# A change to a kernel

A Trainium2 kernel in Tile. Each change is traced through the code before it is run; then its result is given, and at the end why.

## The inputs

From the reference program:

~~~python
D_MODEL = 1024
BATCH = 1
SEQ = 128
DEPTH = 1
DEC_BATCH = 1
DEC_SEQ = 1024
PAST_LEN = 128
GRID_W = 64
D_MIX = D_MODEL
WA = D_MIX // 2
HEAD_A = 64
HA = WA // HEAD_A
WB = D_MIX - WA
HB = 8
BW = WB // HB
R_W = 64
R_A = 64
R_G = 128
D_FF = 2816
CONV_B = 4
CONV_B_LEFT = 2
CONV_F = 3
CONV_F_LEFT = 1
LRU_C = 8.0
N_DIR = 2
EPS = 1e-6
LNX_EPS = 64e-5
KK_EPS = 1e-12
DECAY_SCALE = 0.6065306597126334
P_IN = 3 * WA + R_W + R_A + R_G + 2 * WB
SPLITS = (WA, 2 * WA, 3 * WA, 3 * WA + R_W, 3 * WA + R_W + R_A, 3 * WA + R_W + R_A + R_G,
          3 * WA + R_W + R_A + R_G + WB)
kernel_name = 'hybrid_rwkv7_rglru_prefix_diffusion_step'
~~~

The reference program's inputs, by name, type and shape:

~~~text
x_prompt: float32 [1, 128, 1024]
x_sample: float32 [1, 1024, 1024]
state_rwkv: float32 [1, 1, 2, 8, 64, 64]
state_lru: float32 [1, 1, 2, 512]
c: float32 [1, 1024]
c_ctx: float32 [1024]
ln1_g: float32 [1, 1024]
w_mod: float32 [1, 1024, 6144]
b_mod: float32 [1, 6144]
w_in: float32 [1, 1024, 2816]
rw_w0: float32 [1, 2, 512]
rw_w_up: float32 [1, 2, 64, 512]
rw_a0: float32 [1, 2, 512]
rw_a_up: float32 [1, 2, 64, 512]
rw_g_up: float32 [1, 128, 512]
rw_k_k: float32 [1, 512]
rw_k_a: float32 [1, 512]
rw_r_k: float32 [1, 8, 64]
rw_lnx_g: float32 [1, 512]
rw_lnx_b: float32 [1, 512]
lru_conv_w: float32 [1, 4, 512]
lru_conv_b: float32 [1, 512]
lru_ga_w: float32 [1, 2, 8, 64, 64]
lru_ga_b: float32 [1, 2, 512]
lru_gx_w: float32 [1, 2, 8, 64, 64]
lru_gx_b: float32 [1, 2, 512]
lru_lam: float32 [1, 2, 512]
w_out: float32 [1, 1024, 1024]
ln2_g: float32 [1, 1024]
w_up: float32 [1, 1024, 5632]
ffn_conv_w: float32 [1, 3, 5632]
ffn_conv_b: float32 [1, 5632]
w_down: float32 [1, 2816, 1024]
lnf_g: float32 [1024]
~~~

## The kernel

This version passes the check below. Parts that the changes do not touch are left out, as marked.

~~~python
from contextlib import ExitStack
import concourse.bass as bass
import concourse.tile as tile
from concourse import mybir
from concourse._compat import with_exitstack
F32 = mybir.dt.float32
F32R = mybir.dt.float32r
I32 = mybir.dt.int32
AF = mybir.ActivationFunctionType
OP = mybir.AluOpType
AX = mybir.AxisListType.X
PSUM = bass.MemoryType.PSUM
DRAM = bass.MemoryType.DRAM
DS = 0.6065306597126334
NT = 9
TL = 1024
T = 1152
D = 1024
SPAN = ((0, 384), (384, 768), (768, 1152))
LA = 74
NT4, NAB4, NAG, NP, NL4, NC2 = 2, 4, 10, 1, 6, 6
PK, PX, PU = 4, 2, 4
RA, RL, RI, RK = 4, 1, 3, 2
def beside_all(*gens):
    st = [[g, float(n), 0] for g, n in gens]
    while st:
        s = min(st, key=lambda e: e[2] / e[1])
        try:
            next(s[0])
            s[2] += 1
            yield
        except StopIteration:
            st.remove(s)
def run_all(*gens):
    for _ in beside_all(*gens):
        pass
def seq(*gens):
    for g in gens:
        yield from g
# ... lines 40 to 50 left out
):
    nc = tc.nc
    V, A, G, PE = nc.vector, nc.scalar, nc.gpsimd, nc.tensor
    load = nc.sync.dma_start
    spill = nc.sync.dma_start
    spill_a = nc.scalar.dma_start
    cp = ctx.enter_context(tc.tile_pool(name="const", bufs=1))
    dp = ctx.enter_context(tc.tile_pool(name="dram", bufs=1, space=DRAM))
    psum = {}
    ps_pool = ctx.enter_context(tc.tile_pool(name="ps", bufs=1, space=PSUM))
    def deal(**m):
        psum.clear()
        psum.update({n: [list(b), 0] for n, b in m.items()})
    def bank(name):
        st = psum[name]
        i = st[0][st[1] % len(st[0])]
        st[1] += 1
        return ps_pool.tile([128, 512], F32, name=name, tag=f"b{i}", bufs=1)
    def mm(out, lhsT, rhs, start=True, stop=True):
        PE.matmul(out, lhsT, rhs, start=start, stop=stop, skip_group_check=True)
    def mm3(out, l, r, start=True, stop=True):
        mm(out, l[0], r[0], start, False)
        mm(out, l[0], r[1], False, False)
        mm(out, l[1], r[0], False, stop)
    def r32(ap):
        return ap.bitcast(F32R)
    def round_hi(eng, hi, src):
        if eng is A:
            A.activation(hi, src, AF.Copy)
        else:
            eng.tensor_scalar(hi, src, 1.0, 0.0, op0=OP.mult, op1=OP.add)
    def rest_lo(eng, lo, src, hi):
        eng.tensor_tensor(lo, src, hi.bitcast(F32), op=OP.subtract)
    def vhalf(n, d):
        return n if d == 0 else 1 - n
    def half(i):
        return slice(64 * i, 64 * i + 64)
    def const(name, *shape):
        return cp.tile(list(shape), F32, name=name)
    def rstd(pool, ss, n, inv, eps, name):
        w = pool.tile([128, 4, n], F32, name=name, tag=f"rstd{n}", bufs=2)
        V.tensor_scalar(w[:, 0], ss, inv, eps, op0=OP.mult, op1=OP.add)
        A.activation(w[:, 1], w[:, 0], AF.Sqrt)
        V.reciprocal(w[:, 1], w[:, 1])
        V.tensor_tensor(w[:, 2], w[:, 1], w[:, 1], op=OP.mult)
        V.scalar_tensor_tensor(w[:, 2], w[:, 2], -0.5, w[:, 0], op0=OP.mult, op1=OP.mult)
        V.scalar_tensor_tensor(w[:, 3], w[:, 2], 1.5, w[:, 1], op0=OP.add, op1=OP.mult)
        return w[:, 3]
    def x_rows(i):
        return ins["x_prompt"][0] if i == 0 else ins["x_sample"][0, (i - 1) * 128:i * 128, :]
# ... lines 101 to 103 left out
    r_d = dp.tile([4, 128, T], F32, name="r_d")
    k_d = dp.tile([4, 128, T], F32, name="k_d")
    kk_d = dp.tile([4, 128, T], F32, name="kk_d")
    g_d = dp.tile([4, 128, T], F32, name="g_d")
    y_d = dp.tile([8, 128, T], F32, name="y_d")
    v_d = dp.tile([NT, 128, 4, 2, 128], F32, name="v_d")
    x1_d = dp.tile([NT, 128, D], F32, name="x1_d")
    act_d = dp.tile([22, 2, 128, T // 2], F32, name="act_d")
    ge_d = dp.tile([4, 128, T], F32, name="ge_d")
    xa_d = dp.tile([NT, 128, D], F32, name="xa_d")
    o_d = dp.tile([4, 4, 128, 256], F32, name="o_d")
    s_d = dp.tile([4, 128, 256], F32, name="s_d")
    kb_d = dp.tile([4, NT, 128, 2, 2, 256], F32, name="kb_d")
    tt_d = dp.tile([4, 128, NT, 256], F32, name="tt_d")
    ph = ExitStack()
    stage = ExitStack()
    pc_pool = stage.enter_context(tc.tile_pool(name="pc", bufs=1))
    pr = ph.enter_context(tc.tile_pool(name="pr", bufs=1, side="right"))
    def t4(name="t4", dt=F32):
        return pr.tile([128, T], dt, name=name, tag="t4", bufs=NT4)
    def c2(name="c2", dt=F32):
        return pr.tile([128, 512], dt, name=name, tag="c2", bufs=NC2)
    deal(pv=(2,), nm=(0, 1, 5, 6, 7), md=(2, 3, 4), mm=(0, 1), uk=(2,), ab=(3, 4), dg=(5, 6), iv=(7,))
    s1 = ph.enter_context(tc.tile_pool(name="s1", bufs=1, side="right"))
    abs_ = ExitStack()
    abp = abs_.enter_context(tc.tile_pool(name="ab", bufs=1, side="right"))
    def constp(name, *shape, dt=F32):
        return abp.tile(list(shape), dt, name=name)
    def ab4(name):
        return abp.tile([128, D], F32, name=name, tag="ab4", bufs=NAB4)
    def ag(name):
        return abp.tile([128, 512], F32, name=name, tag="ag", bufs=NAG)
# ... lines 136 to 138 left out
    abi = abi_.enter_context(tc.tile_pool(name="abi", bufs=1))
    def iv(name, tag, bufs=1):
        return abi.tile([128, D], F32, name=name, tag=tag, bufs=bufs)
    def x8(name, dt=F32):
        return s1.tile([128, 2, D], dt, name=name, tag="x8", bufs=2)
    ci = pr.tile([128, 128], I32, name="ci", tag="iota", bufs=2)
    G.iota(ci, pattern=[[1, 128]], base=0, channel_multiplier=-1)
    ident = const("ident", 128, 128)
    V.tensor_scalar(ident, ci, 0.0, None, op0=OP.is_equal)
    crow = c2("crow")[0:16, 0:128]
    load(crow[0:8, :], ins["c_ctx"].rearrange("(k p) -> k p", p=128))
# ... lines 150 to 155 left out
    ROWS = [("b_mod", 48), ("ln1_g", 8), ("ln2_g", 8), ("rw_k_k", 4), ("rw_k_a", 4), ("rw_r_k", 4), ("rw_a0", 8),
            ("rw_w0", 8), ("lru_ga_b", 8), ("lru_gx_b", 8), ("lru_lam", 8), ("state_lru", 8)]
    ROWS2 = [("lru_conv_w", 16), ("lru_conv_b", 4), ("ffn_conv_b", 44)]
    def flat(name):
        a = ins[name]
        names = " ".join("abcdef"[:len(a.shape)])
        return a.rearrange(f"{names} -> ({names})").rearrange("(k p) -> k p", p=128)
    pqs = [nc.scalar, nc.gpsimd]
    pqi = [0]
    def prow():
        pqi[0] += 1
        return pqs[pqi[0] % len(pqs)].dma_start
# ... lines 168 to 194 left out
    pt = bank("md")
    PE.transpose(pt[:, 0:16], crow, ident[0:16, 0:16])
    silx = const("silx", 128, 46)
    V.memset(silx, 0.0)
# ... lines 199 to 201 left out
    V.tensor_scalar(sig, sig, 0.5, 0.5, op0=OP.mult, op1=OP.add)
# ... lines 203 to 205 left out
    for q in range(4):
        V.tensor_copy(qsel[32 * q:32 * q + 32, :], ident[32 * q:32 * q + 32, 32 * q:32 * q + 2])
    pt = bank("md")
    PE.transpose(pt[:, 0:nA], packA[0:nA, :], ident[0:nA, 0:nA])
    PE.transpose(pt[:, 128:128 + nB], packB[0:nB, :], ident[0:nB, 0:nB])
    PE.transpose(pt[:, 256:384], packC, ident)
    colA = const("colA", 128, nA)
    colB = const("colB", 128, nB)
# ... lines 214 to 218 left out
    def col(name, i, n=1):
        o = off[name] + i
        return colA[:, o:o + n]
    def colb(name, i, n=1):
        o = off[name] + i
        return colB[:, o:o + n]
    def scaled(name, src, n, mul, add=0.0):
        t = const(name, 128, n)
        V.tensor_scalar(t, src, mul, add, op0=OP.mult, op1=OP.add)
        return t
# ... lines 229 to 235 left out
    rkh = scaled("rkh", col("rw_r_k", 0, 4), 4, 0.5)
    V.tensor_tensor(rkc, rkh.unsqueeze(2).to_broadcast([128, 4, 2]),
                    hsel.unsqueeze(1).to_broadcast([128, 4, 2]), op=OP.mult)
    modc = const("modc", 128, 48, 2)
    def mod_part(ps, cs, k, w, start):
        q = 32 * (k % 4)
        mm(ps[q:q + 32, cs], silx[:, 2 * k:2 * k + 32], w, start and k < 4, k >= 4)
    def mod_cols(idx, row, n):
        pc = bank("md")
        for m in range(n):
            mm(pc[:, 2 * m:2 * m + 2], row[:, 128 * m:128 * m + 128], qsel)
        pv = pc[:, 0:n * 2].rearrange("p (m j) -> p m j", m=n)
        V.tensor_tensor(modc[:, idx:idx + n, :], pv, col("b_mod", idx, n).unsqueeze(2).to_broadcast([128, n, 2]),
                        op=OP.add)
    A1 = const("A1", 128, 8, 2)
    A2 = const("A2", 128, 8, 2)
    def mod_scale(dst, i, sc_idx, gname):
        V.scalar_tensor_tensor(dst[:, i:i + 2, :], modc[:, sc_idx + i:sc_idx + i + 2, :], 1.0,
                               col(gname, i, 2).unsqueeze(2).to_broadcast([128, 2, 2]), op0=OP.add, op1=OP.mult)
    def pair_rows(name, dt, tag="hl"):
        return s1.tile([128, 2, T], dt, name=name, tag=tag, bufs=4)
# ... lines 257 to 259 left out
    def hilo(k, c):
        return h_hi[k // 2][:, k % 2, c], h_lo[k // 2][:, k % 2, c]
# ... lines 262 to 275 left out
    def win_load(m):
        raw = [s1.tile([128, 512], F32, name="win", tag="xr", bufs=2) for i in range(2)]
        for i, t in enumerate(raw):
            load(t.rearrange("p (k c) -> p k c", k=4), w_in[:, 4 * i:4 * i + 4, 128 * m:128 * m + 128])
        return raw
    EARLY = range(3)
    SEQ = "x0 t0 x1 g0 t1 x2 g1 t2 x3 g2 t3 p g3".split()
    ORDER = [12, 4, 0, 5, 1, 8, 6, 2, 9, 7, 3, 10, 11, *[18 + q for q in EARLY]]
    ORDER += [{"g": 18, "x": 14, "p": 13}[e[0]] + int(e[1:] or 0) for e in SEQ if e[0] in "xp" or e[0] == "g" and int(e[1]) not in EARLY]
    win_raw, win_q = {}, {}
    def mod_room(n):
        b, j = n // 2, n % 2
        if j == 0:
            t = pair_rows("wmod", F32, "hh").rearrange("p k t -> p (k t)")[:, 0:2048]
        elif b < 2:
            t = x8("wmod").rearrange("p i c -> p (i c)")
        elif b == 2:
            t = abi.tile([128, 32, 64], F32, name="wmod", tag="TT", bufs=1).rearrange("p u t -> p (u t)")
        else:
            return [ag("wmod").rearrange("p (k c) -> p k c", k=2) for _ in range(4)]
        return [t.rearrange("p (k c) -> p k c", k=8)]
# ... lines 297 to 305 left out
    def mod_mm(n):
        ps, nk = bank("md"), 8 // len(wmods[n])
        for k in range(8):
            mod_part(ps, slice(0, 256), k, wmods[n][k // nk][:, k % nk, :], True)
        return ps
# ... lines 311 to 350 left out
    def low_rank(f):
        raw = c2("lr")
        hi = abp.tile([128, 512], F32R, name="lr_hi", tag="lr_hi", bufs=1)
        lo = abp.tile([128, 256], F32R, name="lr_lo", tag="lr_lo", bufs=1)
# ... lines 355 to 363 left out
        def product(out, i, d, x_s, cols):
            mm(out, hi[:, 256 * i + 128 * d:256 * i + 128 * d + 128], x_s[:, cols], True, False)
            mm(out, lo[half(i), 128 * d:128 * d + 128], x_s[half(i), cols], False, True)
        return product
    pc_f = [pc_pool.tile([128, 2, 18], F32, name=f"pc{f}") for f in range(4)]
    bon_f = [pc_pool.tile([128, 18], F32, name=f"bon{f}") for f in range(4)]
    dsX = abi.tile([128, 512], F32, name="dsX")
    offX = abi.tile([128, 512], F32, name="offX")
    def cols2(dst, src, lhs, b):
        W = src.shape[-1]
        ps = bank(b)
        mm(ps[0:2, 0:W], lhs, src)
        row = c2("row")
        A.activation(row[0:2, 0:W], ps[0:2, 0:W], AF.Copy)
        yield
        ps = bank(b)
        for t in range(W // 128):
            PE.transpose(ps[:, 2 * t:2 * t + 2], row[0:2, 128 * t:128 * t + 128], ident[0:2, 0:2])
        V.tensor_copy(dst, ps[:, 0:W // 64])
        yield
    def inverse(ds, off_, nu, done):
        X = iv("X", "X").rearrange("p (t s) -> p t s", s=32)
        V.transpose(X, ds.rearrange("p (u t) -> p t u", t=32))
        G.affine_select(X, X, pattern=[[1, 32], [-1, 32]], compare_op=OP.is_gt, fill=0.0, base=0, channel_multiplier=0)
# ... lines 388 to 400 left out
        TT_ = abi.tile([128, 32, 64], F32, name="TT", tag="TT", bufs=1)
        V.transpose(TT_[:, :, 32:64].rearrange("p u t -> p t u"), X)
        yield
        for u0 in range(0, nu, 16):
            TT = TT_[:, u0:u0 + 16, :]
            a2 = abi.tile([128, 512], F32, name="a2", tag="a2", bufs=1)
# ... lines 407 to 431 left out
    def unit_keys(f, k):
        nsq = abp.tile([128, 18], F32, name="nsq", tag="nsq", bufs=2)
# ... lines 434 to 449 left out
    def stage_ab(f):
        low = low_rank(f)
        ds, off_ = ab4("ds"), iv("off", "off", 2)
        class Group:
            def __init__(self, d, tg, sl, data):
                self.d, self.sl, (self.r, self.k, self.kk) = d, sl, data
                self.gi = 3 - tg if d and tg else tg
                self.nx = 8 if tg else 2
                self.W = 64 * self.nx
            def view(self, ap, rev):
                a = ap.rearrange("p (j n t) -> p j n t", n=2, t=64)
                if self.d == 1:
                    a = a[:, ::-1, ::-1, ::-1] if rev else a[:, ::-1, ::-1, :]
                return a
            def slots(self, ap, vh):
                a = ap.rearrange("p (j n) c t -> p j (n c) t", n=2)
                return a[:, :, 0::3, :] if vh == (self.d == 0) else a[:, :, 1:3, :]
            def rates(self):
                W, d, c = self.W, self.d, 4 * self.d + f
                self.b1, self.s = ag("b1")[:, 0:W], ag("s")[:, 0:W]
                ps = bank("ab")
                low(ps[:, 0:W], 1, d, xa_s, self.sl)
                A.activation(self.b1, ps[:, 0:W], AF.Tanh, scale=-0.5, bias=na0h[:, c:c + 1])
                ps = bank("ab")
                low(ps[:, 0:W], 0, d, xw_s, self.sl)
                A.activation(self.s if d == 0 else self.s[:, ::-1], ps[:, 0:W], AF.Tanh, scale=0.5, bias=w0h[:, c:c + 1])
            def keys(self):
                W, b1, s = self.W, self.b1, self.s
                self.kd = ag("kd")[:, 0:W]
                G.tensor_scalar(s, s, 0.5, 0.5, op0=OP.mult, op1=OP.add)
                G.tensor_scalar(self.kd, b1, nka[:, f:f + 1], oka[:, f:f + 1], op0=OP.mult, op1=OP.add)
                V.scalar_tensor_tensor(b1, b1, -1.0, self.kk, op0=OP.add, op1=OP.mult)
                G.tensor_tensor(self.kd, self.kd, self.k, op=OP.mult)
                V.tensor_tensor_scan(s, keep[:, 0:W], s, 0.0, op0=OP.mult, op1=OP.add)
            def powers(self):
                nx, W, d = self.nx, self.W, self.d
                self.P = abp.tile([128, 8, 65], F32, name="P", tag="P", bufs=NP)[:, 0:nx]
                G.memset(self.P[:, :, 0:1], 1.0)
                A.activation(self.P[:, :, 1:65], self.s.rearrange("p (x t) -> p x t", t=64), AF.Exp, scale=-DS)
                A.activation(self.s, self.s, AF.Exp, scale=DS, bias=ln_half)
            def scaled_keys(self):
# ... lines 491 to 494 left out
                KR, BK = self.KR, self.BK = [a.rearrange("p (x c t) -> p x c t", c=2, t=64) for a in kb]
# ... lines 496 to 527 left out
        def bonus(g0, g1, t0):
            G.tensor_tensor(g0.kd, g0.kd, g1.kd, op=OP.add)
            G.tensor_tensor(g0.kd, g0.kd, g0.r, op=OP.mult)
            yield
            yield from cols2(bon_f[f][:, 2 * t0:2 * t0 + g0.W // 64], g0.kd, rkc[:, f, :], "ab")
# ... lines 533 to 562 left out
        def done(u0, TT):
            j = 1 + u0 // 4
            spill_a(tt_d[f, :, j:j + 4, :].rearrange("p j c -> p (j c)"), TT.rearrange("p u t -> p (u t)"))
        bg_i.push(inverse(ds, off_, 32, done))
    def inverse_ctx():
        ds = iv("ds", "off", 2)
        G.memset(ds[:, 512:1024], 0.0)
        A.activation(ds[:, 0:512], dsX, AF.Copy)
        def done(u0, TT):
            spill_a(tt_d[:, :, 0, :].rearrange("f p c -> p f c"), TT.rearrange("p (f u) t -> p f (u t)", f=4))
        yield from inverse(ds, offX, 16, done)
    def win_parts(raw):
        w = x8("winp", F32R)
        hi, lo = w[:, 0], w[:, 1]
        for i, t in enumerate(raw):
            c = slice(512 * i, 512 * i + 512)
            round_hi(G, hi[:, c], t)
            rest_lo(V, lo[:, c], t, hi[:, c])
        return [a.rearrange("p (k c) -> p k c", k=8) for a in (hi, lo)]
    def wtile(m):
        i = ORDER.index(m)
        for a, q in enumerate(ORDER[i:i + 3]):
            if q not in win_raw:
                win_raw[q] = win_load(q)
            if a < 2 and q not in win_q:
                win_q[q] = win_parts(win_raw[q])
        return win_q[m]
    def proj(w, a, b):
        ps = bank("mm")
        for k in range(8):
            mm3(ps[:, 0:b - a], (w[0][:, k, :], w[1][:, k, :]), hilo(k, slice(a, b)), k == 0, k == 7)
            if k % PK == PK - 1 and k < 7:
                yield None
        yield ps
# ... lines 597 to 618 left out
        G.tensor_scalar(sg, sg, 0.5, 0.5, op0=OP.mult, op1=OP.add)
# ... lines 620 to 627 left out
    def p_gate(sh, sl, gh, gl):
        for f in range(4):
            cs = slice(128 * f, 128 * f + 128)
            gt = t4("gt")
            for a, b in SPAN:
                ps = bank("lg")
                mm3(ps[:, 0:b - a], (gh[:, cs], gl[:, cs]), (sh[:, a:b], sl[:, a:b]))
                A.activation(gt[:, a:b], ps[:, 0:b - a], AF.Copy)
                yield
            spill(g_d[f], gt)
    def p_k(f):
        w = wtile(4 + f)
        k = t4("k")
        for a, b in SPAN:
            for ps in proj(w, a, b):
                if ps is None:
                    yield
            A.activation(k[:, a:b], ps[:, 0:b - a], AF.Copy)
            yield
        spill_a(k_d[f], k)
        bg_k.push(unit_keys(f, k))
    def p_r(f):
        w = wtile(f)
        for a, b in SPAN:
            for ps in proj(w, a, b):
                if ps is None:
                    yield
            r = c2("r")[:, 0:b - a]
            A.activation(r, ps[:, 0:b - a], AF.Copy)
            spill_a(r_d[f][:, a:b], r)
            yield
        bg_k.finish()
        bg_a.push(stage_ab(f))
# ... lines 661 to 684 left out
    def taps(ps, dst, a, b, wcol, sh):
        parts = [(0, 128, 128), (128, b, 64)] if a == 0 else [(0, b - a, 64)]
        for c0, c1, n in parts:
            pv = ps[:, c0:c1].rearrange("p (r t) -> p r t", t=n)
            dv = dst[:, c0:c1].rearrange("p (r t) -> p r t", t=n)
            o = slice(max(0, -sh), n - max(0, sh))
            i = slice(max(0, sh), n - max(0, -sh))
            V.scalar_tensor_tensor(dv[:, :, o], pv[:, :, i], wcol, dv[:, :, o], op0=OP.mult, op1=OP.add)
    lru = [Box() for _ in range(4)]
    def lru_w(q):
        gr = lru[q].gr = c2("gw")
        gw = gr.rearrange("p (d g c) -> p d g c", d=2, g=2)
        G.memset(gw, 0.0)
        for gi, nm in ((0, "lru_ga_w"), (1, "lru_gx_w")):
            for e in range(2):
                load(gw[half(e), :, gi, half(e)], ins[nm][0].rearrange("d h i j -> h i d j")[2 * q + e])
    def lru_x(q):
        w = wtile(14 + q)
        L = lru[q]
# ... lines 704 to 714 left out
    def lru_gates(q):
        L = lru[q]
        L.th = [[l4("th"), l4("th")] for d in range(2)]
# ... lines 718 to 721 left out
        for a, b in SPAN:
# ... lines 723 to 726 left out
            for d in range(2):
                c = 4 * d + q
                for gi in range(2):
                    ps = bank("lg")
                    mm3(ps[:, 0:b - a], (gwh[:, d, gi, :], gwl[:, d, gi, :]), (xh, xl))
                    A.activation(L.th[d][gi][:, a:b], ps[:, 0:b - a], AF.Tanh, scale=0.5,
                                 bias=(gab if gi == 0 else gxb)[:, c:c + 1])
        L.scan = bg_l.push(lru_scan(q))
    def lru_scan(q):
        L = lru[q]
# ... lines 737 to 765 left out
        G.tensor_tensor(L.th[0][1], L.th[0][1], L.th[1][1], op=OP.add)
        yield
    def p_g(q):
        w = wtile(18 + q)
        for a, b in SPAN:
            for ps in proj(w, a, b):
                if ps is None:
                    yield
            ge = c2("gelu")[:, 0:384]
            A.activation(ge, ps[:, 0:b - a], AF.Gelu_apprx_tanh)
            spill_a(ge_d[q][:, a:b], ge)
            yield
    def lru_g(q):
        L = lru[q]
        if q not in EARLY:
            yield from p_g(q)
        bg_l.finish(L.scan)
        h = L.th[0][1]
        for a, b in SPAN:
            ge = c2("gelu")[:, 0:384]
            load(ge, ge_d[q][:, a:b])
            V.tensor_tensor(h[:, a:b], h[:, a:b], ge, op=OP.mult)
            yield
        spill(y_d[4 + q], h)
    class Background:
        def __init__(self):
            self.q, self.done = [], set()
        def push(self, g):
            self.q.append(g)
            return g
        def step(self):
            if not self.q:
                return False
            try:
                next(self.q[0])
            except StopIteration:
                self.done.add(id(self.q.pop(0)))
            return True
        def finish(self, g=None):
            while self.q and (g is None or id(g) not in self.done):
                self.step()
    bg_a, bg_l, bg_i, bg_k, bg_p = [Background() for _ in range(5)]
    def beside(gens, *rates):
        credit = [0.0] * 4
        for g in gens:
            for _ in g:
                for i, (b, rate) in enumerate(zip((bg_a, bg_l, bg_i, bg_k), rates)):
                    credit[i] += rate
                    while credit[i] >= 1.0:
                        credit[i] -= 1.0
                        b.step()
                yield
    def drive(g):
        for _ in g:
            pass
# ... lines 821 to 824 left out
    lp = ph.enter_context(tc.tile_pool(name="lp", bufs=1, side="right"))
    bg_i.finish()
    abi_.close()
    deal(mm=(0, 1), lg=(0, 1), pa=(2,), ya=(3,), ca=(4,), yb=(5,), cb=(6,), pb=(7,))
    def rest_of_projection():
        gens = {"x": lru_x, "t": lru_gates, "g": lru_g, "p": p_xg}
        yield from beside([gens[e[0]](*[int(c) for c in e[1:]]) for e in SEQ], 0, RL, 0)
        while bg_l.step():
            yield
        ps = bank("lg")
        PE.transpose(ps[0:8, 0:128], lru_fin, ident)
        lo_ = c2("lru_o")[0:8, 0:128]
        V.tensor_copy(lo_, ps[0:8, 0:128])
        spill(new_lru.rearrange("a b d (q p) -> (a b d q) p", p=128), lo_)
    rs = ExitStack()
    rp = rs.enter_context(tc.tile_pool(name="rp", bufs=1))
    def l4(name, dt=F32):
        return lp.tile([128, T], dt, name=name, tag="l4", bufs=NL4)
    ca = pr.tile([128, 128], I32, name="ca", tag="iota", bufs=2)
    cb = pr.tile([128, 128], I32, name="cb", tag="iota", bufs=2)
    G.iota(ca, pattern=[[0, 2], [1, 64]], base=0, channel_multiplier=-1)
    G.iota(cb, pattern=[[0, 2], [1, 64]], base=0, channel_multiplier=1)
    mask = rp.tile([128, 2, 2, 128], F32, name="mask")
    for h in range(2):
        r = half(h)
        for d in range(2):
            for n in range(2):
                s = vhalf(n, d)
                ck, cr_ = half(1 - s), half(s)
                V.tensor_scalar(mask[r, d, n, ck], ca[r, ck], -64.0 * h, None, op0=OP.is_gt)
                if d == 0:
                    V.tensor_scalar(mask[r, d, n, cr_], ca[r, cr_], -64.0 * h, None, op0=OP.is_ge)
                else:
                    V.tensor_scalar(mask[r, d, n, cr_], cb[r, cr_], 64.0 * h + 63.0, None, op0=OP.is_le)
    class Lane:
        def __init__(self, pool, k, out=None):
            self.out = out or pool
            self.pool, self.k, self.py, self.pc, self.pp = pool, k, "y" + k, "c" + k, "p" + k
        def ring(self, name, n, bufs=2):
            return self.pool.tile([128, n], F32, name=name, tag=name + self.k, bufs=bufs)
        def states(self):
            s_ = [self.pool.tile([128, 2, 128], F32, name=f"S{i}{self.k}") for i in range(2)]
            self.kx = self.pool.tile([128, 2, 2, 2, 128], F32, name="kx" + self.k)
            for t in s_ + [self.kx]:
                G.memset(t, 0.0)
            return s_
    def fetch(L, f, p):
        q = Box()
        q.f, q.p, q.G, q.K, q.X = f, p, {}, {}, {}
        q.KR = L.ring("KR", 512).rearrange("p (d n t) -> p d n t", d=2, n=2)
        q.V = L.ring("VS", 512).rearrange("p (n d t) -> p n d t", n=2, d=2)
        q.T = L.ring("TTp", 256).rearrange("p (d e t) -> p d e t", d=2, e=2)
        load(q.KR.rearrange("p d n t -> p d (n t)"), kb_d[f, p, :, :, 0, :])
        load(q.T.rearrange("p d e t -> p (d e t)"), tt_d[f, :, p, :])
        load(q.V.rearrange("p n d t -> p n (d t)"),
             v_d[p, :, f].rearrange("p d c -> p (d c)").unsqueeze(1).to_broadcast([128, 2, 256]))
        return q
    def fetch_keys(L, q, n_):
        cs = slice(128 * n_, 128 * n_ + 128)
        bk = L.ring("BK", 256).rearrange("p (d t) -> p d t", d=2)
        load(bk, kb_d[q.f, q.p, :, :, 1, cs])
        if n_ == 1:
            for e in range(2):
                A.activation(L.kx[half(e), :, :, e, :], q.KR[half(e)], AF.Copy)
        q.X[n_] = bk, L.kx[:, :, n_]
    FO = 2
    WL = V
    use = [A, V]
    def copy(eng, dst, src):
        if eng is A:
            A.activation(dst, src, AF.Copy)
        else:
            eng.tensor_copy(dst, src)
    def prep(L, q, n_):
        gm = L.ring("G", 512).rearrange("p (d e t) -> p d e t", e=2, d=2)
        km = L.ring("Kt", 256)
        bk, kx = q.X.pop(n_)
        ps = bank(L.pp)
        for d in range(2):
            mm(ps[:, 256 * d:256 * d + 256], bk[:, d], kx[:, d].rearrange("p e t -> p (e t)"))
        V.tensor_tensor(gm, ps.rearrange("p (d e t) -> p d e t", e=2, d=2),
                        mask[:, :, n_].unsqueeze(2).to_broadcast([128, 2, 2, 128]), op=OP.mult)
        x = 2 * q.p + n_
        G.tensor_tensor(bk, bk, pc_f[q.f][:, :, x:x + 1].to_broadcast([128, 2, 128]), op=OP.mult)
        yield
        ps = bank(L.pp)
        for d in range(2):
            PE.transpose(ps[:, 128 * d:128 * d + 128], bk[:, d], ident)
        A.activation(km, ps[:, 0:256], AF.Copy)
        q.G[n_] = gm
        q.K[n_] = km.rearrange("p (d t) -> p d t", d=2)
        yield
    def chain(L, pairs):
        ring, S_buf = [0], L.states()
        def next_state():
            ring[0] += 1
            return S_buf[ring[0] % 2]
# ... lines 922 to 925 left out
        yield from prep(L, qs[0], 0)
        Sc = None
        for hi, (i, n_) in enumerate(hops):
            f, p = pairs[i]
            if n_ == 0 and i + 1 < len(pairs):
                qs[i + 1] = fetch(L, *pairs[i + 1])
            if i + 1 < len(pairs):
# ... lines 933 to 937 left out
            if n_ == 0:
                if p == 0:
                    o = oX[:, 128 * f:128 * f + 128]
                else:
                    o = L.out.tile([128, 256], F32, name="o", tag="o" + L.k, bufs=OB if L.out is L.pool else OC)
                    if p > 4:
                        load(o, o_d[f, p - 5])
                    o = o.rearrange("p (d c) -> p d c", d=2)
            if n_ == 0 and p == 5 and (i == 0 or pairs[i - 1] != (f, 4)):
                Sc = next_state()
                load(Sc.rearrange("p d c -> p (d c)"), s_d[f])
            if n_ == 0 and (p < 2):
                Sc = next_state()
                if p:
                    s_in = L.ring("Si", 128, 1).rearrange("p (d j) -> p d j", d=2)
                    load(s_in, ins["state_rwkv"][0, 0].rearrange("d (f e) i j -> f (e i) d j", e=2)[f])
                    ps = bank(L.pp)
                    for d in range(2):
                        for e in range(2):
                            mm(ps[half(e), 64 * d:64 * d + 64], s_in[half(e), d, :], ident[half(e), half(e)])
                for e in range(2):
                    if p:
                        V.tensor_copy(Sc[half(e), :, half(e)], ps[half(e), 0:128].rearrange("p (d i) -> p d i", d=2))
                    else:
                        V.memset(Sc[half(e), :, half(e)], 0.0)
            last = p == NT - 1 and n_ == 1
            if not last:
                Sn = next_state()
                x = 2 * p + n_
                G.tensor_tensor(Sn, Sc, pc_f[f][:, :, x:x + 1].to_broadcast([128, 2, 128]), op=OP.mult)
            py = bank(L.py)
            for d in range(2):
                mm(py[:, 128 * d:128 * d + 128], q.KR[:, d, n_], Sc[:, d, :], d == 0, False)
            for e in range(2):
                for d in range(2):
                    vh = vhalf(n_, d)
                    mm(py[half(1 - vh), 128 * d + 64 * e:128 * d + 64 * e + 64], q.G[n_][half(vh), d, e, half(1 - vh)],
                       q.V[half(vh), n_, d, half(e)], False, True)
            R = L.ring("R", 128)
            for d in range(2):
                sh = half(1 - vhalf(n_, d))
                copy(use[d], R[sh], py[sh, 128 * d:128 * d + 128])
            yield
            ps = bank(L.pc)
            for e in range(2):
                for d in range(2):
                    sh = half(1 - vhalf(n_, d))
                    mm(ps[sh, half(e)], q.T[sh, d, e, :], R[sh, half(e)])
            for d in range(2):
                sh = half(1 - vhalf(n_, d))
                copy(use[d], q.V[sh, n_, d, :], ps[sh, 0:128])
            next(ahead, None)
            yield
            if not last:
                ps = bank(L.pc)
                for d in range(2):
                    for e in range(2):
                        mm(ps[half(e), 64 * d:64 * d + 64], q.K[n_][:, d, half(e)], q.V[:, n_, d, half(e)])
                for e in range(2):
                    sb = Sn[half(e), :, half(e)]
                    V.tensor_tensor(sb, ps[half(e), 0:128].rearrange("p (d i) -> p d i", d=2), sb, op=OP.add)
                Sc = Sn
            for e in range(2):
                for d in range(2):
                    vh = vhalf(n_, d)
                    mm(py[half(vh), 128 * d + 64 * e:128 * d + 64 * e + 64], q.G[n_][:, d, e, half(vh)],
                       q.V[:, n_, d, half(e)], False, True)
            for d in range(2):
                vh = half(vhalf(n_, d))
                dst, src = o[vh] if p == 0 else o[vh, d if p < 5 else 1 - d], py[vh, 128 * d:128 * d + 128]
                if p > 4 or (p == 0 and n_ == 1):
                    V.tensor_tensor(dst, src, dst, op=OP.add)
                else:
                    A.activation(dst, src, AF.Copy)
            for _ in ahead:
                pass
            yield
            if p == 0 and n_ == 1:
                ctx_final(L, f, Sc)
                if f % 2:
                    bg_p.push(late_post(None, f // 2, oX))
            elif p > 4 and n_ == 1:
                bg_p.push(late_post(f, p, o))
            elif n_ == 1:
                spill(o_d[f, 4 - p], o.rearrange("p d c -> p (d c)"))
                if p == 4 and (i + 1 == len(pairs) or pairs[i + 1] != (f, 5)):
                    spill(s_d[f], Sc.rearrange("p d c -> p (d c)"))
    def late_post(f, p, o):
        yield from post(f, p, o)
    def ctx_final(L, f, Sc):
        ps = bank(L.pp)
        for d in range(2):
            for e in range(2):
                re = half(e)
                mm(ps[re, 64 * d:64 * d + 64], Sc[re, d, re], ident[re, re])
        so = rp.tile([128, 2, 64], F32, name="so", tag="so", bufs=1)
        V.tensor_copy(so.rearrange("p d j -> p (d j)"), ps[:, 0:128])
        spill(new_rwkv[0, 0].rearrange("d (f e) i j -> f (e i) d j", e=2)[f], so)
    oX = rp.tile([128, 512], F32, name="oX")
    E, LATE = range(1, 5), range(5, NT)
    lane_a = chain(Lane(rp, "a"), [(0, p) for p in E] + [(f, 0) for f in range(4)] + [(2, p) for p in range(1, NT)])
    lane_b = chain(Lane(rp, "b"), [(1, p) for p in E] + [(3, p) for p in range(1, NT)])
    PB = 2
    TM = 3
    XA = V
    WM = 3
    PO = V
    YB = 2
    YS = 1
    XP = 2
    FL = 88
    XC = 3
    OC = 3
    OB = 3
    LB = 52
    def take(g, n):
        for _ in range(n):
            next(g)
            yield
    run_all((take(lane_a, LA), LA), (take(lane_b, LB), LB), (rest_of_projection(), 12 + (54 - 6 * len(EARLY)) * 4 // PK))
    ph.close()
    use[1] = A
    pqs = ExitStack()
    pq = pqs.enter_context(tc.tile_pool(name="pq", bufs=1))
    p3s = ExitStack()
    pw = p3s.enter_context(tc.tile_pool(name="pw", bufs=1, side="right"))
    lcds = ExitStack()
    lcd = lcds.enter_context(tc.tile_pool(name="lcd", bufs=1, side="right"))
    p3x = ExitStack()
    p3 = p3x.enter_context(tc.tile_pool(name="p3", bufs=1, side="right"))
    def of_output(name):
        return pw if name in ("woh", "wol", "yb", "ybh", "ybl") else p3
    lane_c, lane_d = [chain(Lane(lcd, k, pq), [(f, p) for p in LATE]) for f, k in ((0, "c"), (1, "d"))]
    def p2(name, dt=F32, bufs=2):
        return of_output(name).tile([128, 512], dt, name=name, tag=name, bufs=bufs)
    lnx = pq.tile([128, D], F32, name="lnx").rearrange("p (q c) -> p q c", q=2)
    for i, nm in enumerate(("rw_lnx_g", "rw_lnx_b")):
        load(lnx[:, i, :], ins[nm][0:1, :].to_broadcast([128, 512]))
    def p1(name):
        return pq.tile([128, 2, 128], F32, name=name, tag=name, bufs=PB)
    def post(f, p, ov):
        vt, gt, sq = p1("v"), p1("gd"), p1("osq")
        if f is not None:
            tt = slice(9 - p, p + 1, 2 * p - 9)
            hs_ = slice(128 * f, 128 * f + 128)
            lg, lb = [lnx[:, i, hs_].unsqueeze(1).to_broadcast([128, 2, 128]) for i in range(2)]
            load(vt, v_d[tt, :, f, 0, :].rearrange("t p c -> p t c"))
            load(gt, g_d[f].rearrange("p (t c) -> p t c", c=128)[:, tt, :])
            bon = bon_f[f].rearrange("p (t e) -> p t e", e=2)[:, tt, :]
        else:
            ov = ov.rearrange("p (t c) -> p t c", c=128)[:, 2 * p:2 * p + 2, :]
            lg, lb = [lnx[:, i, 256 * p:256 * p + 256].rearrange("p (f c) -> p f c", f=2) for i in range(2)]
            load(vt, v_d[0, :, 2 * p:2 * p + 2, 0, :])
            load(gt, g_d[2 * p:2 * p + 2, :, 0:128].rearrange("f p t -> p f t"))
            bon = pq.tile([128, 2, 2], F32, name="bonX", tag="bonX", bufs=2)
            for i in range(2):
                V.tensor_copy(bon[:, i, :], bon_f[2 * p + i][:, 0:2])
        def heads(ap):
            return ap.rearrange("p t (e i) -> p t e i", e=2)
        def spread(ap):
            return ap.unsqueeze(3).to_broadcast([128, 2, 2, 64])
        mu = pq.tile([128, 2, 2, 2], F32, name="mu", tag="mu", bufs=2)
        V.tensor_reduce(mu[:, 0], heads(ov), axis=AX, op=OP.add)
        V.tensor_scalar(mu[:, 0], mu[:, 0], 1.0 / 64.0, None, op0=OP.mult)
        V.tensor_tensor(heads(ov), heads(ov), spread(mu[:, 0]), op=OP.subtract)
        A.activation(sq, ov, AF.Square)
        PO.tensor_tensor(heads(vt), heads(vt), spread(bon), op=OP.mult)
        yield
        V.tensor_reduce(mu[:, 1], heads(sq), axis=AX, op=OP.add)
        rv = rstd(pq, mu[:, 1].rearrange("p t e -> p (t e)"), 4, 1.0 / 64.0, 64e-5, "rv")
        PO.tensor_tensor(vt, vt, lb, op=OP.add)
        yield
        V.tensor_tensor(heads(ov), heads(ov), spread(rv.rearrange("p (t e) -> p t e", e=2)), op=OP.mult)
        PO.tensor_tensor(ov, ov, lg, op=OP.mult)
        yield
        V.tensor_tensor(sq, ov, vt, op=OP.add)
        yield
        ps = bank("po")[:, 0:256].rearrange("p (t c) -> p t c", c=128)
        for t in range(2):
            PE.transpose(ps[:, t, :], sq[:, t, :], ident)
        V.tensor_tensor(gt, ps, gt, op=OP.mult)
        if f is not None:
            spill(y_d[f].rearrange("p (t c) -> p t c", c=128)[:, tt, :], gt)
        else:
            spill(y_d[2 * p:2 * p + 2, :, 0:128].rearrange("f p t -> p f t"), gt)
        yield
    def posts(n):
        for _ in range(n):
            bg_p.step()
            yield
    def mod_rest(i0, i1):
        for idx in range(i0, i1, 4):
# ... lines 1130 to 1139 left out
            row = p2("tm")
            A.activation(row, ps, AF.Copy)
            mod_cols(idx, row, 4)
            yield
    def gate_rows(dst, idx, b):
        for q in range(2):
            for n_ in range(2):
                ps = bank(b)
                for m in range(4):
                    i = idx + 4 * n_ + m
                    PE.transpose(ps[:, 128 * m:128 * m + 128], modc[:, i, q:q + 1].to_broadcast([128, 128]), ident)
                A.activation(dst[:, q, 512 * n_:512 * n_ + 512], ps, AF.Copy)
    def gate_row(pool, idx, q, b):
        dst = pool.tile([128, D], F32, name="g1b", tag="g1b", bufs=1)
        for n_ in range(2):
            ps = bank(b)
            for m in range(4):
                i = idx + 4 * n_ + m
                PE.transpose(ps[:, 128 * m:128 * m + 128], modc[:, i, q:q + 1].to_broadcast([128, 128]), ident)
            A.activation(dst[:, 512 * n_:512 * n_ + 512], ps, AF.Copy)
        return dst
    def row4(name, bufs, dt=F32):
        return of_output(name).tile([128, D], dt, name=name, tag=name, bufs=bufs)
    def wout_row(k, eng):
        whi, wlo = row4("woh", 4, F32R), row4("wol", 4, F32R)
        for n_ in range(2):
            cs, wr = slice(512 * n_, 512 * n_ + 512), p2("wm", bufs=WM)
            load(wr, ins["w_out"][0, 128 * k:128 * k + 128, cs])
            round_hi(eng, whi[:, cs], wr)
            rest_lo(WL, wlo[:, cs], wr, whi[:, cs])
        return whi, wlo
    wo2, gate_last = [], []
    def mix_load(j, i):
        y = p2("yb", bufs=YB)
        load(y.rearrange("p (f t) -> p f t", f=4),
             y_d[4 * j:4 * j + 4, :, 128 * i:128 * i + 128].rearrange("f p t -> p f t"))
        return y
    def mix_split(y, eng=V):
        yh, yl = p2("ybh", F32R, YS), p2("ybl", F32R, YS)
        round_hi(A, yh, y)
        rest_lo(eng, yl, y, yh)
        return yh, yl
    def mix_mm(ps, k, y, w, cs):
        c = slice(128 * k, 128 * k + 128)
        mm3(ps, (y[0][:, c], y[1][:, c]), (w[k][0][:, cs], w[k][1][:, cs]), k == 0, k == 3)
    EN = {"V": V, "G": G, "A": A}
    XS = "VV"
    def gated(x, tm, ps, g, eng=V):
        V.tensor_tensor(tm, ps, g, op=OP.mult)
        eng.tensor_tensor(x, x, tm, op=OP.add)
# ... lines 1190 to 1217 left out
    two = (2, 4)
    deal(ya=(3,), yb=(5,), yc=(0,), yd=(1,), pa=two, pb=two, pc=two, pd=two, ca=two[::-1], cb=two[::-1], cc=two[::-1],
         cd=two[::-1], md=(6,), wo=(7,), po=two)
# ... lines 1221 to 1231 left out
    s2 = ctx.enter_context(tc.tile_pool(name="s2", bufs=1))
    p4p = p4s.enter_context(tc.tile_pool(name="p4", bufs=1, side="right"))
    def p4(name, dt=F32, bufs=2):
        return p4p.tile([128, D], dt, name=name, tag=name, bufs=bufs)
    wf = ctx.enter_context(tc.tile_pool(name="wf", bufs=1))
    TH = T // 2
    f_hi, f_lo = [s2.tile([128, 8, TH], F32R, name=n) for n in ("f_hi", "f_lo")]
    t_hi, t_lo = [s2.tile([128, 3, 4, TH], F32R, name=n) for n in ("t_hi", "t_lo")]
    zf = s2.tile([128, 2, 4, TH], F32, name="zf")
    SU, HF, HT, LF, LT, ZC = [{"V": V, "G": G, "A": A}[c] for c in 'VAAVVA']
    def second_norm(a, i, x1):
        xt = p4("xt", bufs=1)
        for n_ in range(2):
# ... lines 1245 to 1256 left out
        ts = p4p.tile([128, 3, 4, 64], F32, name="ts", tag="ts", bufs=1)
# ... lines 1258 to 1269 left out
    deal(mm=(0,), tr=(1,))
    g1b = [gate_row(p4p, 16, 0, "tr"), gate_last[0]]
    def load_tile(i):
        x = p4("x", bufs=XC)
        y = mix_load(0, i)
        load(x, xa_d[i])
        return y, x
# ... lines 1277 to 1279 left out
    for a, i in enumerate(seq_t):
# ... lines 1281 to 1285 left out
        for n_ in range(2):
# ... lines 1287 to 1296 left out
        ss = cp.tile([128, 1], F32, name="ss", tag="ss", bufs=2)
        A.activation(tm, x1, AF.Square, accum_out=ss)
        rr = rstd(cp, ss, 1, 1.0 / D, 1e-6, "rs2")
        V.tensor_scalar(tm, x1, rr, None, op0=OP.mult)
# ... lines 1301 to 1305 left out
    NF = 22
    s3 = ctx.enter_context(tc.tile_pool(name="s3", bufs=1))
    z_hi, z_lo = [s3.tile([128, 2, 4, TH], F32R, name=n) for n in ("z_hi", "z_lo")]
    u_r, u_n = [zf[:, i, k] for i in range(2) for k in range(4)], [0]
    def next_u():
        u_n[0] += 1
        return u_r[u_n[0] % len(u_r)]
    NW, NRAW, NS, AH, NWF = 6, 4, 2, 4, 1
    SE, LO, HI, ME = 'GGGG', 'GGGGGGG', 'AAAAAAA', 'V'
    w_r = [[(wf if i < NWF else s3).tile([128, 512], F32R, name=f"w{n}{i}") for n in "hl"] for i in range(NW)]
    def half_raw():
        return wf.tile([128, 512], F32, name="raw", tag="raw", bufs=NRAW)
    def s_tile():
        return wf.tile([128, 512], F32, name="S", tag="S", bufs=NS)
    def half_t(name, bufs):
        return s3.tile([128, TH], F32, name=name, tag=name, bufs=bufs)
    CH = ((0, 320), (320, TH))
    deal(x=(0,), y=(1,), z=(2,), v=(3,), x2=(4,), y2=(5,), z2=(6,), v2=(7,))
# ... lines 1324 to 1346 left out
    def prepare():
        n = len(w_q)
        if n < 7 * NF:
            src = next(gens[n // 7])
            hi, lo = w_r[n % NW]
            round_hi(EN[HI[n % 7]], hi, src)
            rest_lo(EN[LO[n % 7]], lo, src, hi)
            w_q.append([t.rearrange("p (k c) -> p k c", k=4) for t in (hi, lo)])
    def conv(u, src, m, w):
        sv, dv = [t.rearrange("p (r t) -> p r t", t=64) for t in (src, u)]
        A.activation(u, src, AF.Identity, scale=fcw[:, 1, m:m + 1], bias=colb("ffn_conv_b", m))
        yield
        V.scalar_tensor_tensor(dv[:, :, 1:64], sv[:, :, 0:63], fcw[:, 0, m:m + 1], dv[:, :, 1:64], op0=OP.mult, op1=OP.add)
        V.scalar_tensor_tensor(dv[:, :, 0:63], sv[:, :, 1:64], fcw[:, 2, m:m + 1], dv[:, :, 0:63], op0=OP.mult, op1=OP.add)
    def joint(u1, u2, c1, c2_, m):
        V.scalar_tensor_tensor(u1[:, 63:64], c2_[:, 0:1], fcw[:, 2, m:m + 1], u1[:, 63:64], op0=OP.mult, op1=OP.add)
        V.scalar_tensor_tensor(u2[:, 0:1], c1[:, 63:64], fcw[:, 0, m:m + 1], u2[:, 0:1], op0=OP.mult, op1=OP.add)
    late = []
    def later(g):
        next(g)
        late.append(g)
    def run_late():
        while late:
            for _ in late.pop(0):
                pass
    def gate_and_spill(q, h, a, b):
        A.activation(a, a, AF.Gelu_apprx_tanh)
        yield
        EN[ME].tensor_tensor(a, a, b, op=OP.mult)
        spill(act_d[q.m, h], a)
    NC, NQ = 3, 4
    def finish_product(q, j, c):
        a, b = CH[c]
        ps = q.ps[into[j]][c][:, 0:b - a]
# ... lines 1381 to 1390 left out
        elif j == 2:
            if c == 0:
                q.ua1, q.c11 = next_u(), s3.tile([128, 1], F32, name="c11", tag="c11", bufs=2)
# ... lines 1394 to 1426 left out
                def last():
                    yield from conv(q.ua2, q.c12, q.m, TH)
                    joint(q.ua1, q.ua2, q.c11.to_broadcast([128, 64]), q.c12, q.m)
                    g = [gate_and_spill(q, 0, q.ua1, q.ub1), gate_and_spill(q, 1, q.ua2, q.ub2)]
                    for e in g:
                        next(e)
                    late.extend(g)
                later(last())
    FO = 5
# ... lines 1436 to 1439 left out
        q.m, q.ps = m, {}
# ... lines 1441 to 1458 left out
    deal(acc=range(8))
    if True:
        NR = 6
        room = [t.rearrange("p k t -> p (k t)") for t in (f_hi, f_lo)]
        room += [t.rearrange("p i k t -> p (i k t)") for t in (t_hi, t_lo, z_hi, z_lo)]
        at = [0] * len(room)
        def cut(n):
            for i, t in enumerate(room):
                if at[i] + n <= t.shape[1]:
                    at[i] += n
                    return t[:, at[i] - n:at[i]]
# ... lines 1470 to 1485 left out
        NSRC = 3
        def fetch_down(g0, k):
# ... lines 1488 to 1496 left out
            src = s3.tile([128, 2, 192], F32, name="src", tag="src", bufs=NSRC)
# ... lines 1498 to 1503 left out
        def down(acc_i, i, k, w, a):
            c = slice(128 * i, 128 * i + 128)
            for n_ in range(2):
                cs = slice(512 * n_, 512 * n_ + 512)
                mm3(acc_i[n_], (a[0][:, c], a[1][:, c]), (w[0][:, cs], w[1][:, cs]), k == 0, k == NF - 1)
        def finish(t, acc_i):
            t, x1 = seq_t[t], x_r[t % 2]
            ss = cp.tile([128, 2], F32, name="ss3", tag="ss3", bufs=2)
            for n_ in range(2):
                cs = slice(512 * n_, 512 * n_ + 512)
                load(x1[n_], x1_d[t, :, cs])
                V.tensor_tensor(tm[:, cs], acc_i[n_], g2b[:, min(t, 1), cs], op=OP.mult)
                V.tensor_tensor(x1[n_], x1[n_], tm[:, cs], op=OP.add)
                A.activation(tm[:, cs], x1[n_], AF.Square, accum_out=ss[:, n_:n_ + 1])
            for n_ in range(2):
                V.tensor_tensor(x1[n_], x1[n_], lnf[:, 512 * n_:512 * n_ + 512], op=OP.mult)
            V.tensor_tensor(ss[:, 0:1], ss[:, 0:1], ss[:, 1:2], op=OP.add)
            rr = rstd(cp, ss[:, 0:1], 1, 1.0 / D, 1e-6, "rs3")
            A.activation(x1[0], x1[0], AF.Copy, scale=rr)
            V.tensor_scalar(x1[1], x1[1], rr, None, op0=OP.mult)
            for n_ in range(2):
                cs = slice(512 * n_, 512 * n_ + 512)
                load(y_prompt[0, :, cs] if t == 0 else y_sample[0, (t - 1) * 128:t * 128, cs], x1[n_])
        KE = 3
# ... lines 1528 to 1548 left out
_INS = ['x_prompt', 'x_sample', 'state_rwkv', 'state_lru', 'c', 'c_ctx', 'ln1_g', 'w_mod', 'b_mod', 'w_in',
# ... lines 1550 to 1552 left out
_OUTS = [((1, 128, 1024), 'float32'), ((1, 1024, 1024), 'float32'), ((1, 1, 2, 8, 64, 64), 'float32'),
         ((1, 1, 2, 512), 'float32')]
def kernel(**inputs):
# ... lines 1556 to 1562 left out
    for name in _INS:
        a = _np.ascontiguousarray(inputs[name])
        arrays[f"in_{name}"] = a
        aps[name] = nc.dram_tensor(f"in_{name}", a.shape, _mybir.dt.from_np(a.dtype), kind="ExternalInput").ap()
    for i, (shape, dtype) in enumerate(_OUTS):
        dt = _mybir.dt.from_np(_np.dtype(dtype))
        outs.append(nc.dram_tensor(f"out_{i}", shape, dt, kind="ExternalOutput").ap())
# ... lines 1570 to 1574 left out
~~~

## The check

Each version is built for the chip and then run in the instruction-level simulator with its race detector on. The run must end, and the outputs must be finite and agree with the reference within bounds. A version can fail by a data race, a semaphore race, a deadlock, NaN or inf, wrong values, a read of memory that it has not written, or a refusal by the build. The simulator fills memory that was never written with NaN and refuses most reads of bytes that still belong to an earlier tile. Tile gives a tile its slot at its first write; tiles of one tag take their slots in the order in which the code first writes them, while other ready work may be reordered; a deadlock over slots is found when the kernel is built. The race detector takes semaphore waits and drains, with what follows from them, as order. Queue order serves between TensorE's matmuls and transposes, except in the row-tile case below; on another engine it does not order a compute instruction's write after an earlier compute instruction's read, whatever the distance. It also counts as data races, when nothing orders them, two engines on one PSUM bank and 32-partition quadrant, reads included; two matmuls from different row tiles of one tiling mode into one bank and quadrant; and two Pool instructions in which different Q7 cores both read or both write the same 16 partitions, the cores being counted from each operand's start partition. A wait on an engine's compute instruction covers its earlier compute instructions. Most reads of SBUF or PSUM bytes last written under another tensor's name are refused, padding included.

## Change 1, to the kernel above

~~~diff
--- before.py
+++ after.py
@@ -112,7 +112,7 @@
     ge_d = dp.tile([4, 128, T], F32, name="ge_d")
     xa_d = dp.tile([NT, 128, D], F32, name="xa_d")
     o_d = dp.tile([4, 4, 128, 256], F32, name="o_d")
-    s_d = dp.tile([4, 128, 256], F32, name="s_d")
+    s_d = dp.tile([4, 128, 128], F32, name="s_d")
     kb_d = dp.tile([4, NT, 128, 2, 2, 256], F32, name="kb_d")
     tt_d = dp.tile([4, 128, NT, 256], F32, name="tt_d")
     ph = ExitStack()
@@ -825,7 +825,7 @@
     lp = ph.enter_context(tc.tile_pool(name="lp", bufs=1, side="right"))
     bg_i.finish()
     abi_.close()
-    deal(mm=(0, 1), lg=(0, 1), pa=(2,), ya=(3,), ca=(4,), yb=(5,), cb=(6,), pb=(7,))
+    deal(mm=(0, 1), lg=(0, 1), pa=(2, 7), ya=(3,), ca=(4,), yb=(5,), cb=(6,), pb=(7, 2))
     def rest_of_projection():
         gens = {"x": lru_x, "t": lru_gates, "g": lru_g, "p": p_xg}
         yield from beside([gens[e[0]](*[int(c) for c in e[1:]]) for e in SEQ], 0, RL, 0)
@@ -863,11 +863,7 @@
         def ring(self, name, n, bufs=2):
             return self.pool.tile([128, n], F32, name=name, tag=name + self.k, bufs=bufs)
         def states(self):
-            s_ = [self.pool.tile([128, 2, 128], F32, name=f"S{i}{self.k}") for i in range(2)]
-            self.kx = self.pool.tile([128, 2, 2, 2, 128], F32, name="kx" + self.k)
-            for t in s_ + [self.kx]:
-                G.memset(t, 0.0)
-            return s_
+            return [self.pool.tile([128, 2, 64], F32, name=f"S{i}{self.k}") for i in range(2)]
     def fetch(L, f, p):
         q = Box()
         q.f, q.p, q.G, q.K, q.X = f, p, {}, {}, {}
@@ -883,10 +879,7 @@
         cs = slice(128 * n_, 128 * n_ + 128)
         bk = L.ring("BK", 256).rearrange("p (d t) -> p d t", d=2)
         load(bk, kb_d[q.f, q.p, :, :, 1, cs])
-        if n_ == 1:
-            for e in range(2):
-                A.activation(L.kx[half(e), :, :, e, :], q.KR[half(e)], AF.Copy)
-        q.X[n_] = bk, L.kx[:, :, n_]
+        q.X[n_] = bk
     FO = 2
     WL = V
     use = [A, V]
@@ -898,12 +891,13 @@
     def prep(L, q, n_):
         gm = L.ring("G", 512).rearrange("p (d e t) -> p d e t", e=2, d=2)
         km = L.ring("Kt", 256)
-        bk, kx = q.X.pop(n_)
-        ps = bank(L.pp)
+        bk = q.X.pop(n_)
+        pe = [bank(L.pp) for e in range(2)]
         for d in range(2):
-            mm(ps[:, 256 * d:256 * d + 256], bk[:, d], kx[:, d].rearrange("p e t -> p (e t)"))
-        V.tensor_tensor(gm, ps.rearrange("p (d e t) -> p d e t", e=2, d=2),
-                        mask[:, :, n_].unsqueeze(2).to_broadcast([128, 2, 2, 128]), op=OP.mult)
+            for e in range(2):
+                mm(pe[e][:, 128 * d:128 * d + 128], bk[half(e), d], q.KR[half(e), d, n_])
+        for e in range(2):
+            V.tensor_tensor(gm[:, :, e], pe[e][:, 0:256].rearrange("p (d t) -> p d t", d=2), mask[:, :, n_], op=OP.mult)
         x = 2 * q.p + n_
         G.tensor_tensor(bk, bk, pc_f[q.f][:, :, x:x + 1].to_broadcast([128, 2, 128]), op=OP.mult)
         yield
@@ -945,7 +939,7 @@
                     o = o.rearrange("p (d c) -> p d c", d=2)
             if n_ == 0 and p == 5 and (i == 0 or pairs[i - 1] != (f, 4)):
                 Sc = next_state()
-                load(Sc.rearrange("p d c -> p (d c)"), s_d[f])
+                load(Sc.rearrange("p d i -> p (d i)"), s_d[f])
             if n_ == 0 and (p < 2):
                 Sc = next_state()
                 if p:
@@ -955,19 +949,19 @@
                     for d in range(2):
                         for e in range(2):
                             mm(ps[half(e), 64 * d:64 * d + 64], s_in[half(e), d, :], ident[half(e), half(e)])
-                for e in range(2):
-                    if p:
-                        V.tensor_copy(Sc[half(e), :, half(e)], ps[half(e), 0:128].rearrange("p (d i) -> p d i", d=2))
-                    else:
-                        V.memset(Sc[half(e), :, half(e)], 0.0)
+                    V.tensor_copy(Sc.rearrange("p d i -> p (d i)"), ps[:, 0:128])
+                else:
+                    V.memset(Sc, 0.0)
             last = p == NT - 1 and n_ == 1
             if not last:
                 Sn = next_state()
                 x = 2 * p + n_
-                G.tensor_tensor(Sn, Sc, pc_f[f][:, :, x:x + 1].to_broadcast([128, 2, 128]), op=OP.mult)
+                G.tensor_tensor(Sn, Sc, pc_f[f][:, :, x:x + 1].to_broadcast([128, 2, 64]), op=OP.mult)
             py = bank(L.py)
             for d in range(2):
-                mm(py[:, 128 * d:128 * d + 128], q.KR[:, d, n_], Sc[:, d, :], d == 0, False)
+                for e in range(2):
+                    c = 128 * d + 64 * e
+                    mm(py[:, c:c + 64], q.KR[half(e), d, n_], Sc[half(e), d, :], d == 0 and e == 0, False)
             for e in range(2):
                 for d in range(2):
                     vh = vhalf(n_, d)
@@ -993,9 +987,8 @@
                 for d in range(2):
                     for e in range(2):
                         mm(ps[half(e), 64 * d:64 * d + 64], q.K[n_][:, d, half(e)], q.V[:, n_, d, half(e)])
-                for e in range(2):
-                    sb = Sn[half(e), :, half(e)]
-                    V.tensor_tensor(sb, ps[half(e), 0:128].rearrange("p (d i) -> p d i", d=2), sb, op=OP.add)
+                sb = Sn.rearrange("p d i -> p (d i)")
+                V.tensor_tensor(sb, ps[:, 0:128], sb, op=OP.add)
                 Sc = Sn
             for e in range(2):
                 for d in range(2):
@@ -1021,7 +1014,7 @@
             elif n_ == 1:
                 spill(o_d[f, 4 - p], o.rearrange("p d c -> p (d c)"))
                 if p == 4 and (i + 1 == len(pairs) or pairs[i + 1] != (f, 5)):
-                    spill(s_d[f], Sc.rearrange("p d c -> p (d c)"))
+                    spill(s_d[f], Sc.rearrange("p d i -> p (d i)"))
     def late_post(f, p, o):
         yield from post(f, p, o)
     def ctx_final(L, f, Sc):
@@ -1029,7 +1022,7 @@
         for d in range(2):
             for e in range(2):
                 re = half(e)
-                mm(ps[re, 64 * d:64 * d + 64], Sc[re, d, re], ident[re, re])
+                mm(ps[re, 64 * d:64 * d + 64], Sc[re, d, :], ident[re, re])
         so = rp.tile([128, 2, 64], F32, name="so", tag="so", bufs=1)
         V.tensor_copy(so.rearrange("p d j -> p (d j)"), ps[:, 0:128])
         spill(new_rwkv[0, 0].rearrange("d (f e) i j -> f (e i) d j", e=2)[f], so)
~~~

### Trace

1. The hunks, in order.
- `s_d`: DRAM shape [4,128,256] becomes [4,128,128].
- `deal`: `pa=(2, 7)`, `pb=(7, 2)`; PSUM tags `b2` and `b7` now serve both lanes.
- `states`: `S0`/`S1` shrink to [128,2,64]; `kx` and three GpSimd memsets go.
- `fetch_keys`: the ScalarE copies of `q.KR` into `L.kx` go; `q.X[n_]` holds `bk` alone.
- `prep`: two banks `pe[0]`, `pe[1]`; four matmuls with K=64; two VectorE multiplies into `gm[:, :, e]`.
- `chain`: load of `s_d[f]`; one copy or memset of the whole `Sc`; decay broadcast to [128,2,64]; four K=64 matmuls into `py`; one add into `Sn`; spill of `Sc`.
- `ctx_final`: `Sc[re, d, :]` as stationary operand.

2. Shapes of the state in DRAM. `Sc.rearrange("p d i -> p (d i)")` is [128,128], and `s_d[f]` is [128,128]. The spill at `p == 4`, `n_ == 1` and the load at `p == 5` agree. Lane a writes `s_d[0]`, since (0,4) is followed by (0,0); lane c reads it. All 128 columns are written before the read.

3. Removed memsets. Is a state buffer read before it is written? For lane a, pair (0,1), `n_ == 0`: `next_state()` gives `S_buf[1]`, filled whole by `V.tensor_copy(Sc.rearrange(...), ps[:, 0:128])`. The four matmuls before it cover partitions 0-63 and 64-127, columns 0-63 and 64-127. Then `Sn = S_buf[0]` is written whole by `G.tensor_tensor(Sn, Sc, ...)`. For `p == 0`, `V.memset(Sc, 0.0)` covers it; for lanes c and d the load does. The removed instructions carried waits that Tile derived for `kx` and the padded state; later readers of `q.KR` get their own from the load in `fetch`.

4. Bank rotation in the first phase. Each `deal` entry has its own counter. Lane a: `prep` n=0 takes `pe[0]` = b2 (count 0), `pe[1]` = b7 (count 1), the transposes b2 (count 2); `s_in` takes b7 (count 3). The next `prep` takes b2, b7, b2; the one after b7, b2, b7. Two consecutive calls always give different tags, so `pe[0]` and `pe[1]` never share a bank. In the later phase `two = (2, 4)` gives the same alternation for `pa` to `pd`.

5. Can the shared tags deadlock? Each tag has `bufs=1`, so a tile needs its predecessor released. In `prep` both multiplies that read `pe[e]` stand before the first `yield`. The transposes are followed by `A.activation(km, ps[:, 0:256], AF.Copy)` before the second. The `s_in` block and `ctx_final` read their bank with no `yield` between. The other lane therefore never writes a b2 or b7 tile ahead of a pending reader in program order, and no cycle forms in the printed lines.

6. The matmuls in `prep`. `mm(pe[e][:, 128*d:128*d+128], bk[half(e), d], q.KR[half(e), d, n_])`: stationary [64,128], moving [64,128], both starting at partition 64e, output [128,128] at partition 0. Order: (d0,e0) to bank A, (d0,e1) to bank B, (d1,e0) to A, (d1,e1) to B. Row tile 0 writes only A, row tile 64 only B. Each has `start=True`; the second one in a bank clears bits, not data, and nothing accumulates later. The old form multiplied all of `bk[:, d]` by a `kx` that was zero outside `half(e)`, which is the same sum. `gm[:, :, e]` and `mask[:, :, n_]` are both [128,2,128], with one PSUM input per instruction. The two banks exist to keep the row tiles apart, and here they do.

7. The matmuls into `py`. `py = bank(L.py)` is one tile: b3 for lane a, b5 for lane b. First hop:
- (d0,e0): `py[:, 0:64]`, operands on partitions 0-63, start true.
- (d0,e1): `py[:, 64:128]`, operands on partitions 64-127, start false.
- (d1,e0): `py[:, 128:192]`, partitions 0-63.
- (d1,e1): `py[:, 192:256]`, partitions 64-127.
`q.KR[half(e), d, n_]` is [64,128], so each has K=64, M=128 and writes all four quadrants. The Trainium skill, "TensorE: Matmul & The Clock Gate", takes the row tile from the start partition of the operands: row 0 for e=0, row 64 for e=1. All four have one shape, so one tiling mode.

8. Is there an order between (d0,e0) and (d0,e1)? They are neighbours in the TensorE queue, same bank, same quadrants, different row tiles. The Trainium skill, "PSUM — Partial Sum Buffer", states that different row tiles may not use one bank at the same time, that software has to synchronise them, and that disjoint columns do not help because the unit is bank by quadrant. The check excludes row tiles from queue order and names this pair as a data race. What could order them is a semaphore wait or drain. The columns 0:64 and 64:128 are disjoint, so no data dependency links them; both are TensorE writes, which Tile leaves in queue order; both read the same `Sc` and `q.KR` tiles, already complete before the first. No instruction of another engine reads `py` until `copy(use[d], R[sh], ...)`, after all four. The pair is unordered on the first hop of every lane.

9. Contrast with the unchanged row-tiled matmuls. In the `q.G` group, `vh` differs for d=0 and d=1, and the outputs go to `py[half(1 - vh), ...]`: different row tiles land on different partition halves. The `s_in`, `q.T` and `ctx_final` matmuls likewise pair row tile 64e with output partitions 64e. The old `q.KR` product used K=128, one row tile.

10. Accumulation bits in `py`. The first matmul writes 128 partitions with start true and clears the whole bank on all quadrants. The other three find clear bits in columns 64:256 and overwrite, then set them. The later `q.G` matmuls with start false add. The values would match the old block-diagonal product.

11. State update. `ps[half(e), 64*d:64*d+64]` fills [128,128] in (d, i) order, matching `Sn.rearrange("p d i -> p (d i)")`; the add has one PSUM input and follows the GpSimd write of `Sn` through Tile's dependency. At the last hop (`p == 8`, `n_ == 1`) both are skipped as before. `Sc[re, d, :]` in `ctx_final` is [64,64], the block that `Sc[re, d, re]` named.

12. Space only shrinks. Lines 922-925 and 933-937 of `chain`, which call `fetch_keys` and build `ahead`, are left out.

13. Weighing. Shapes, first writes, bits and slot order close in steps 2-6, 10 and 11, so the build should succeed. Step 8 leaves one fault that holds on every schedule: row tiles 0 and 64 writing bank b3 (b5 for lane b) on all quadrants with only queue order between them, met at the first hop. The forecast is a PSUM bank conflict reported as a data race.

Verdict before the run: it fails with a data race (chance of passing: 7 in 100).

### Result

The version failed with a data race.

~~~text
PsumBankConflict: PSUM bank conflict (core 0): PE WRITE(ya_5410) and the earlier PE WRITE(ya_5410) both use PSUM bank 1, partitions 0-31, and nothing orders them: the earlier instruction is PE instruction #2868 and engine PE is only synchronized with PE instructions through #2864. PSUM collision: two Tensor Engine matmuls from different row tiles (stationary operands at SBUF partitions 0 and 64, tiling mode 64x128) write the same PSUM bank quadrant (partitions 0-127 and 0-127) without ordering. The PE array runs different row tiles of one tiling mode concurrently; on trn2 this is NRT error 1004 (PSUM_COLLISION) at 4 or more fp32 columns per matmul and silently wrong sums at 1-2 columns.
Prior Instruction I-5411 :  PE Matmult wait:S[DVE_49]>=742 out=[dt.float32@ya_5410_set:[[512, 128], [1, 64]]] in=[dt.float32@S1a_5291_set:[[128, 64], [1, 64]], dt.float32@KR_5292_set:[[512, 64], [1, 128]]] start_tensor_calc=True stop_tensor_calc=False tile_size=(64, 128) tile_position=(0, 0) 
Current Instruction I-5412 :  PE Matmult out=[dt.float32@ya_5410_set+64:[[512, 128], [1, 64]]] in=[dt.float32@S1a_5291_set+8192:[[128, 64], [1, 64]], dt.float32@KR_5292_set+32768:[[512, 64], [1, 128]]] start_tensor_calc=False stop_tensor_calc=False tile_size=(64, 128) tile_position=(64, 0) 
~~~

## Trying a fix

Step 8 found it. I-5411 and I-5412 are (d0,e0) and (d0,e1) into `py` (`ya_5410`), from row tiles 0 and 64; tile offset 64 is the second column block. PE #2868 is unwaited, since synchronization reaches only #2864. A K=128 product from one staged state cures all four.

~~~diff
--- before.py
+++ after.py
@@ -864,4 +864,6 @@
             return self.pool.tile([128, n], F32, name=name, tag=name + self.k, bufs=bufs)
         def states(self):
+            self.sd = self.pool.tile([128, 2, 128], F32, name="sd" + self.k)
+            G.memset(self.sd, 0.0)
             return [self.pool.tile([128, 2, 64], F32, name=f"S{i}{self.k}") for i in range(2)]
     def fetch(L, f, p):
@@ -958,9 +960,9 @@
                 x = 2 * p + n_
                 G.tensor_tensor(Sn, Sc, pc_f[f][:, :, x:x + 1].to_broadcast([128, 2, 64]), op=OP.mult)
+            for e in range(2):
+                copy(use[e], L.sd[half(e), :, half(e)], Sc[half(e)])
             py = bank(L.py)
             for d in range(2):
-                for e in range(2):
-                    c = 128 * d + 64 * e
-                    mm(py[:, c:c + 64], q.KR[half(e), d, n_], Sc[half(e), d, :], d == 0 and e == 0, False)
+                mm(py[:, 128 * d:128 * d + 128], q.KR[:, d, n_], L.sd[:, d, :], d == 0, False)
             for e in range(2):
                 for d in range(2):
~~~

Both products into `py` now use all 128 input rows, so no row-tile pair remains there. The copies refresh only the diagonal blocks of `sd`; the others stay zero. Stored, decayed and spilled states stay compact, `kx` stays gone. Per lane `sd` adds 256 columns against the 1280 that the change freed. The risk left is a later fault in the rotated banks that the first message hid; the unchanged row-tiled groups keep separate partition halves, so passing is likely. Chance of passing: 88 in 100.

The patched version passed the check.

The run confirms the cure for the simulator; the patched version was not run on a chip. The two `q.KR` products into `py` now come from one row tile; the first `q.G` group still writes `py` from both row tiles, on different partition halves. Given up are the K=64 split there and part of the saving in padding: `sd` returns as a staging tile. Each hop gains two copies, and as each lane has one `sd`, they wait for the previous hop's products. The code shows no other place to mend; the two edits were tested only together.

## Why change 1 failed

The message and the Trainium skill, "PSUM — Partial Sum Buffer", both state this rule. Before the change, `kx` and the padded state, zero outside `half(e)`, let each product contract over 128 partitions in one row tile. A chip would be harmed: each matmul writes 64 fp32 columns, and both sources give error 1004 from 4 columns up (not run on a chip).

The trace in hindsight. Step 8 decided it, naming the pair that the message prints. Step 9 is false in one detail: the `q.T` matmuls, `mm(ps[sh, half(e)], q.T[sh, d, e, :], R[sh, half(e)])`, take their row tile and output partitions from `sh`, which depends on `d` and `n_`, not on `e`; the two row tiles still land on different partition halves, so its conclusion holds. The "b3" of steps 7 and 13 is the pool tag; the message places `ya_5410` in bank 1. `S1a_5291` fits step 3's `S_buf[1]` and the first hop. The rotation counts of step 4 and the slot order of step 5 rested on the left-out lines of `chain` named in step 12. The patched version leaves `deal` and `prep` as the change made them, so its pass bears out that the slots do not deadlock and, for the simulator, that the split in `prep` is clean. It also bears out the compact state of steps 2, 3 and 11. Step 10's claim of matching values for the four K=64 matmuls into `py` was not run. The trace named no second fault, and none appeared.

To carry over. When a K=128 matmul is split into K=64 matmuls on `half(e)` operands, list the operand start partition, bank and output partitions of each.
